# A change to a kernel

A Trainium2 kernel in Tile. Each change is traced through the code before it is run; then its result is given, and at the end why.

## The inputs

From the reference program:

~~~python
D_MODEL = 1024
BATCH = 1
SEQ = 256
DEPTH = 2
CHUNK = 64
D_MIX = D_MODEL
CONV_GROUPS = 8
CONV_GROUP_DIM = 64
W_CONV = CONV_GROUPS * CONV_GROUP_DIM
CONV_K = 3
LRU_HEADS = 8
LRU_HEAD_DIM = 64
W_LRU = LRU_HEADS * LRU_HEAD_DIM
LRU_CONV_K = 4
RG_C = 8.0
D_IN_TOT = 3 * W_CONV + 2 * W_LRU
D_FF = 3584
N_EXPERTS = 8
TOP_K = 2
N_DENSE = (DEPTH + 1) // 2
N_MOE = DEPTH // 2
EPS = 1e-6
kernel_name = "hybrid_shortconv_rglru_moe_trunk"
_drawn_inputs = setup_inputs
def setup_inputs(seed: int = 0) -> dict:
    key = jax.random.key(seed)
    ks = jax.random.split(key, 24)
    f32 = jnp.float32
    nrm = lambda k, shape, fan_in: jax.random.normal(k, shape, f32) * (fan_in ** -0.5)
    u = jax.random.uniform(ks[11], (DEPTH, W_LRU), f32, minval=0.9, maxval=0.999)
    a0 = u ** (1.0 / RG_C)
    lam = jnp.log(a0) - jnp.log1p(-a0)
    return {
        "x": jax.random.normal(ks[0], (BATCH, SEQ, D_MODEL), f32),
        "norm_mix": 1.0 + 0.02 * jax.random.normal(ks[1], (DEPTH, D_MODEL), f32),
        "norm_ffn": 1.0 + 0.02 * jax.random.normal(ks[2], (DEPTH, D_MODEL), f32),
        "norm_final": 1.0 + 0.02 * jax.random.normal(ks[3], (D_MODEL,), f32),
        "w_in": nrm(ks[4], (DEPTH, D_MODEL, D_IN_TOT), D_MODEL),
        "conv_w": nrm(ks[5], (DEPTH, CONV_K, W_CONV), CONV_K),
        "lru_conv_w": nrm(ks[6], (DEPTH, LRU_CONV_K, W_LRU), LRU_CONV_K),
        "lru_conv_b": 0.02 * jax.random.normal(ks[7], (DEPTH, W_LRU), f32),
        "lru_wa": nrm(ks[8], (DEPTH, LRU_HEADS, LRU_HEAD_DIM, LRU_HEAD_DIM), LRU_HEAD_DIM),
        "lru_ba": 0.02 * jax.random.normal(ks[9], (DEPTH, W_LRU), f32),
        "lru_wx": nrm(ks[10], (DEPTH, LRU_HEADS, LRU_HEAD_DIM, LRU_HEAD_DIM), LRU_HEAD_DIM),
        "lru_bx": 0.02 * jax.random.normal(ks[12], (DEPTH, W_LRU), f32),
        "lru_lambda": lam,
        "w_out": nrm(ks[13], (DEPTH, D_MIX, D_MODEL), D_MIX),
        "ffn_w_gate": nrm(ks[14], (N_DENSE, D_MODEL, D_FF), D_MODEL),
        "ffn_w_up": nrm(ks[15], (N_DENSE, D_MODEL, D_FF), D_MODEL),
        "ffn_w_down": nrm(ks[16], (N_DENSE, D_FF, D_MODEL), D_FF),
        "w_router": nrm(ks[17], (N_MOE, D_MODEL, N_EXPERTS), D_MODEL),
        "moe_w_gate": nrm(ks[18], (N_MOE, N_EXPERTS, D_MODEL, D_FF), D_MODEL),
        "moe_w_up": nrm(ks[19], (N_MOE, N_EXPERTS, D_MODEL, D_FF), D_MODEL),
        "moe_w_down": nrm(ks[20], (N_MOE, N_EXPERTS, D_FF, D_MODEL), D_FF),
    }
def setup_inputs(seed=0):
    import zlib
    import numpy as np
    out = dict(_drawn_inputs(seed))
    spreads = {}
    factors = {'norm_final': 8.996, 'lru_ba': 26.99, 'lru_bx': 8.0}
    for name, (base, spread) in spreads.items():
        noise = np.random.default_rng([zlib.crc32(name.encode()), seed]).standard_normal(out[name].shape)
        drawn = base * np.exp(spread * noise) if base else spread * noise
        out[name] = __import__('jax').numpy.asarray(drawn.astype(out[name].dtype))
    for name, factor in factors.items():
        out[name] = (out[name] * factor).astype(out[name].dtype)
    return out
~~~

## The kernel

This version passes the check below. Lines that stand in the diff are not repeated here, as marked.

~~~python
from contextlib import ExitStack
import concourse.bass as bass
import concourse.tile as tile
from concourse import mybir
from concourse._compat import with_exitstack
F32 = mybir.dt.float32
F16 = mybir.dt.float16
I32 = mybir.dt.int32
AF = mybir.ActivationFunctionType
OP = mybir.AluOpType
PSUM = bass.MemoryType.PSUM
P = 128
T = 256
D = 1024
KD = D // P
NE = 8
NG = 14
CAP = 96
EPS = 1e-6
SX = 16.0
SY = 4.0
# ... lines 22 to 29 stand in the diff
                  ("bx", 8), ("lam", 8), ("wr", 64)):
    _SMALL[_name] = (_n, _n + _w)
    _n += _w
NSMALL = _n
@with_exitstack
def trunk(ctx: ExitStack, tc: tile.TileContext, x, w, small, gates, last, out):
    nc = tc.nc
    V, S, PE, G = nc.vector, nc.scalar, nc.tensor, nc.gpsimd
    const = ctx.enter_context(tc.tile_pool(name="const", bufs=1))
    rawp = ctx.enter_context(tc.tile_pool(name="rawp", bufs=RAW))
    spl = ctx.enter_context(tc.tile_pool(name="spl", bufs=SPLIT))
    wk = ctx.enter_context(tc.tile_pool(name="wk", bufs=1))
    pp = ctx.enter_context(tc.tile_pool(name="pp", bufs=4, space=PSUM))
    def t4(n, shape=(P, 4, T), dt=F32, **kw):
        return wk.tile(list(shape), dt, name=n, tag=n, **kw)
    def mm(shape=(P, 2, T), dt=F32):
        return pp.tile(list(shape), dt, name="mm", tag="mm", bufs=4)
    def acc(shape=(P, 2, T), dt=F32):
        return pp.tile(list(shape), dt, name="acc", tag="acc", bufs=4)
    xT = t4("xT", (P, KD, T))
    for k in range(0, KD, 2):
        nc.sync.dma_start(xT[:, k:k + 2], x[:, k:k + 2])
    sm = const.tile([P, NSMALL], F32, name="sm")
    nc.sync.dma_start(sm, small)
    par = {n: sm[:, a:b] for n, (a, b) in _SMALL.items()}
    raw, parts = {}, {}
    state = {"loaded": 0, "split": 0}
    NT = w.shape[0]
    def load(upto):
# ... lines 59 to 71 stand in the diff
            i = state["split"]
            load(i + 1)
# ... lines 74 to 82 stand in the diff
    identf = const.tile([P, P], F32, name="identf")
    V.tensor_scalar(identf, jp, 0.0, None, op0=OP.is_equal)
    onesf = const.tile([P, 1], F32, name="onesf")
    V.memset(onesf, 1.0)
    nsp = const.tile([P, 8], F32, name="nsp")
    psp = const.tile([P, 8], F32, name="psp")
    lws = const.tile([P, 32], F32, name="lws")
    wrg = const.tile([P, KD, NE], F32, name="wrg")
    def constants():
        lam = par["lam"]
        lt = const.tile([P, 6, 8], F32, name="lt")
        V.tensor_scalar(lt[:, 0], lam, -1.0, None, op0=OP.mult)
        V.tensor_tensor(lt[:, 1], lam, lt[:, 0], op=OP.min)
        S.activation(lt[:, 2], lt[:, 1], AF.Exp)
        V.tensor_scalar(lt[:, 3], lt[:, 2], 2.0, None, op0=OP.add)
        V.reciprocal(lt[:, 3], lt[:, 3])
        V.tensor_tensor(lt[:, 2], lt[:, 2], lt[:, 3], op=OP.mult)
        V.tensor_tensor(lt[:, 3], lt[:, 2], lt[:, 2], op=OP.mult)
        V.tensor_scalar(lt[:, 4], lt[:, 3], 1.0 / 17.0, None, op0=OP.mult)
        for k in range(7, 0, -1):
            V.scalar_tensor_tensor(lt[:, 4], lt[:, 4], 1.0 / (2 * k + 1), lt[:, 3], op0=OP.add, op1=OP.mult)
        V.scalar_tensor_tensor(lt[:, 4], lt[:, 4], 1.0, lt[:, 2], op0=OP.add, op1=OP.mult)
        V.tensor_scalar(lt[:, 5], lt[:, 0], 0.0, 4.0, op0=OP.max, op1=OP.mult)
        V.scalar_tensor_tensor(psp, lt[:, 4], 8.0, lt[:, 5], op0=OP.mult, op1=OP.add)
        V.scalar_tensor_tensor(psp, lt[:, 4], 8.0, psp, op0=OP.mult, op1=OP.add)
        V.scalar_tensor_tensor(psp, lt[:, 5], 1.0, psp, op0=OP.mult, op1=OP.add)
        V.tensor_scalar(nsp, psp, -1.0, None, op0=OP.mult)
        V.tensor_tensor(wrg, par["wr"].rearrange("p (k e) -> p k e", k=KD),
                        par["nf"][:, 8:16, None].to_broadcast([P, KD, NE]), op=OP.mult)
    nrm = {}
    def squares(ssq, sqs):
# ... lines 114 to 124 stand in the diff
        S.activation(sd, sd, AF.Sqrt)
        V.reciprocal(r, sd)
        return r, sd
    def spread(cols, o):
        for c in range(2):
            PE.transpose(o[:, c * P:(c + 1) * P], cols[:, c:c + 1].to_broadcast([P, P]), identf)
    def limited(sd):
        sdl = wk.tile([P, 2], F32, name="sdl", bufs=2)
        rl = wk.tile([P, 2], F32, name="rl", bufs=2)
        V.tensor_scalar(sdl, sd, 1.0 / (8.0 * SX), None, op0=OP.max)
        V.reciprocal(rl, sdl)
        o = mm((P, T))
        spread(rl, o)
        rs = wk.tile([P, T], F32, name="rs", bufs=2)
# ... lines 139 to 158 stand in the diff
        for k in range(KD):
            chunk(h, k, gcol, o)
        nrm["rr"] = None
        return h, sd
    def residual(accs, gcol):
        sqs = [t4("uc"), t4("r")]
        h = t4("h", (P, 2, KD, T), F16)
        for d in range(KD):
            V.scalar_tensor_tensor(xT[:, d], accs[d // 2][:, d % 2], OUT_SCALE, xT[:, d], op0=OP.mult, op1=OP.add)
            chunk(h, d, gcol, nrm["rs"])
            S.activation(sqs[d // 4][:, d % 4], xT[:, d], AF.Square)
        got = {}
# ... lines 171 to 177 stand in the diff
        def finish():
            o = acc((P, T))
            spread(got["q"], o)
            nrm["rr"] = wk.tile([P, T], F32, name="rr", bufs=2)
            S.activation(nrm["rr"], o, AF.Copy)
            return got["sd"]
        return h, sums, finish
# ... lines 185 to 193 stand in the diff
        pos["t"] += n
        return list(range(i, i + n))
    def proj(h, look):
        (i,) = take()
        split(i + 1)
        wt = parts.pop(i)
        o = mm()
        for k in range(KD):
            for c in range(2):
                mm3(o[:, c], wt, slice(k * 256 + c * P, k * 256 + (c + 1) * P), h[:, 0, k], h[:, 1, k],
                    start=(k == 0 and c == 0), stop=(k == KD - 1))
        split(i + 1 + look)
        return o
    def mixer(l, h, sums, finish, later):
        deferred = sums is not None
        cw = par["cw"][:, l * 12:(l + 1) * 12].rearrange("p (j k) -> p j k", j=4)
        lw = (par["lw"] if deferred else lws)[:, l * 16:(l + 1) * 16].rearrange("p (j k) -> p j k", j=4)
        col = lambda n, j: par[n][:, l * 4 + j:l * 4 + j + 1]
        us = [proj(h, 2) for s in range(2)]
        if deferred:
            sums()
        gs = [proj(h, 2)]
        sd = finish()
        rr = nrm["rr"]
        uc = t4("uc")
        for s in range(2):
            o = us[s]
            if rr is not None:
                u = t4(("cs", "a")[s], (P, 2, T))
                V.tensor_tensor(u, o, both(rr), op=OP.mult)
                o = u
            for c in range(2):
                j = 2 * s + c
                S.activation(uc[:, j], o[:, c], AF.Identity, scale=lw[:, j, 3:4], bias=col("lb", j))
                for d in range(1, 4):
                    V.scalar_tensor_tensor(uc[:, j, d:], o[:, c, :T - d], lw[:, j, 3 - d:4 - d], uc[:, j, d:],
                                           op0=OP.mult, op1=OP.add)
        gs.append(proj(h, 2))
        later(sd)
        ge = t4("ge")
        for s in range(2):
            o = gs[s]
            sl = slice(2 * s, 2 * s + 2)
            if rr is not None:
                V.tensor_tensor(ge[:, sl], o, both(rr), op=OP.mult)
                S.activation(ge[:, sl], ge[:, sl], AF.Gelu_apprx_tanh)
            else:
                S.activation(ge[:, sl], o, AF.Gelu_apprx_tanh, scale=IN_SCALE)
# ... lines 242 to 254 stand in the diff
            sl = slice(2 * s, 2 * s + 2)
            if rr is not None:
                V.tensor_tensor(cs[:, sl], o, both(rr2), op=OP.mult)
# ... lines 258 to 263 stand in the diff
            S.activation(th[:, j], r[:, j], AF.Tanh, scale=psp[:, l * 4 + j:l * 4 + j + 1])
        a2 = t4("r")
        S.activation(a2, a, AF.Square)
        V.tensor_tensor(ig, ig, uc, op=OP.mult)
        V.scalar_tensor_tensor(th, a2, 1.0, th, op0=OP.add, op1=OP.mult)
        V.memset(a[:, :, 0:1], 0.0)
        S.activation(th, th, AF.Sqrt)
        c_gate(1)
        V.tensor_tensor(th, th, ig, op=OP.mult)
        flat = lambda t: t.rearrange("p j t -> p (j t)")
        hs = t4("uc")
        V.tensor_tensor_scan(flat(hs), flat(a), flat(th), 0.0, op0=OP.mult, op1=OP.add)
        yb = wk.tile([P, 2, 4, T], F16, name="yb", tag="ge")
        yf = t4("r")
        V.scalar_tensor_tensor(yf, hs, SY, ge, op0=OP.mult, op1=OP.mult)
        S.activation(yb[:, 0], yf, AF.Copy)
        V.tensor_tensor(yb[:, 1], yf, yb[:, 0], op=OP.subtract)
        cv, co = t4("ig"), t4("a")
        for s in range(2):
            o = proj(h, 2)
            V.tensor_tensor(cv[:, 2 * s:2 * s + 2], o, cs[:, 2 * s:2 * s + 2], op=OP.mult)
            for j in (2 * s, 2 * s + 1):
                S.activation(co[:, j], cv[:, j], AF.Copy, scale=cw[:, j, 2:3])
                for d in range(1, 3):
                    V.scalar_tensor_tensor(co[:, j, d:], cv[:, j, :T - d], cw[:, j, 2 - d:3 - d], co[:, j, d:],
                                           op0=OP.mult, op1=OP.add)
            if rr is not None:
                V.tensor_tensor(co[:, 2 * s:2 * s + 2], co[:, 2 * s:2 * s + 2], both(rr), op=OP.mult)
        ya = t4("th")
        yc = wk.tile([P, 2, 4, T], F16, name="yc", tag="cs")
        b_scale = SY if rr is not None else SY * IN_SCALE
        for s in range(2):
            o = proj(h, 2)
            sl = slice(2 * s, 2 * s + 2)
            V.scalar_tensor_tensor(ya[:, sl], o, b_scale, co[:, sl], op0=OP.mult, op1=OP.mult)
            S.activation(yc[:, 0, sl], ya[:, sl], AF.Copy)
            V.tensor_tensor(yc[:, 1, sl], ya[:, sl], yc[:, 0, sl], op=OP.subtract)
        accs = [acc() for _ in range(4)]
        for n, kk in enumerate((4, 6, 0, 2)):
            (i,) = take()
            split(i + 1)
            wt = parts.pop(i)
            order = [(q, d) for q in range(2) for d in range(KD)]
            if n == 3:
                order = [(q, d) for d in range(KD) for q in range(2)]
            for q, d in order:
                y, k = (yb, kk + q - 4) if kk >= 4 else (yc, kk + q)
                mm3(accs[d // 2][:, d % 2], wt, slice(q * D + d * P, q * D + (d + 1) * P), y[:, 0, k], y[:, 1, k],
                    start=(n == 0 and q == 0 and d % 2 == 0), stop=(n == 3 and q == 1))
            split(i + 3)
        return accs
    def gate_up(ig, iu, h, n, between=None):
        if isinstance(iu, int):
            split(iu + 1)
        wts = [parts.pop(ig), parts.pop(iu)]
        if 4 * n <= 512:
            banks = [mm((P, 2, 2, n))]
            o = [[banks[0][:, a, c] for c in range(2)] for a in range(2)]
            first = {(0, 0)}
        else:
            banks = [mm((P, 2, n)) for _ in range(2)]
            o = [[banks[c][:, a] for c in range(2)] for a in range(2)]
            first = {(0, 0), (0, 1)}
        for a in range(2):
            for k in range(KD):
                for c in range(2):
                    mm3(o[a][c], wts[a], slice(k * 256 + c * P, k * 256 + (c + 1) * P), h(0, k), h(1, k),
                        start=(k == 0 and (a, c) in first), stop=(k == KD - 1))
# ... lines 332 to 349 stand in the diff
            V.tensor_tensor(hd[:, 1, sl], hf, hd[:, 0, sl], op=OP.subtract)
        return hd
    def ffn(l, h, sums, finish, later):
        hh = lambda part, k: h[:, part, k]
        accs = []
        def down(g, i, hd):
            split(i + 1)
            wt = parts.pop(i)
            if g == 0:
                accs.extend(acc() for _ in range(4))
            order = [(c, d) for c in range(2) for d in range(KD)]
            if g == NG - 1:
                order = [(c, d) for d in range(KD) for c in range(2)]
# ... lines 363 to 368 stand in the diff
            banks = gate_up(ig, iu, hh, T, finish if g == 1 else None)
            split(idn + 1 + 3)
            if g == 0:
                sums()
# ... lines 373 to 381 stand in the diff
        while waiting:
            down(*waiting.pop(0))
        return accs
    def moe(l, accs):
        base = pos["t"]
        gcol = par["nf"][:, l * 8:(l + 1) * 8]
        B = lambda n, *s, dt=F32: wk.tile([P, *s], dt, name=n)
        half = D // 2
# ... lines 390 to 413 stand in the diff
        V.tensor_tensor(above, lj, le, op=OP.is_gt)
        V.tensor_tensor(same, lj, le, op=OP.is_equal)
        V.tensor_tensor(same, same, earlier[:, None].to_broadcast([P, 2, NE, NE]), op=OP.mult)
        V.tensor_tensor(above, above, same, op=OP.add)
        rk, sel = B("rk", 2, NE), B("sel", 2, NE)
        V.tensor_reduce(rk, above, axis=mybir.AxisListType.X, op=OP.add)
        V.tensor_scalar(sel, rk, 2.0, None, op0=OP.is_lt)
        cnt = mm((P, 2, NE))
        PE.matmul(cnt[:, 0], upto, sel[:, 0], start=True, stop=True, skip_group_check=True)
        PE.matmul(cnt[:, 1], onesq, sel[:, 0], start=False, stop=False, skip_group_check=True)
        PE.matmul(cnt[:, 1], upto, sel[:, 1], start=False, stop=True, skip_group_check=True)
        slot = B("slot", 2, NE)
        V.tensor_tensor(slot, cnt, sel, op=OP.mult)
        rS = B("rS", 2)
        V.tensor_tensor(rS, ss[:, 0], ss[:, 1], op=OP.add)
        V.tensor_scalar(rS, rS, 1.0 / (D * SX * SX), EPS / (SX * SX), op0=OP.mult, op1=OP.add)
        S.activation(rS, rS, AF.Sqrt)
        V.reciprocal(rS, rS)
        def gather(e):
            oh = wk.tile([P, 2, CAP], F32, name="oh", tag="rs", bufs=2)
# ... lines 434 to 448 stand in the diff
            return he
        hes = {0: gather(0)}
        mx, ex, sv = B("mx", 2), B("ex", 2, NE), B("sv", 2)
        V.tensor_reduce(mx, lg, axis=mybir.AxisListType.X, op=OP.max)
        V.tensor_tensor(ex, lg, mx[:, :, None].to_broadcast([P, 2, NE]), op=OP.subtract)
        for c in range(2):
            V.tensor_scalar(ex[:, c], ex[:, c], rS[:, c:c + 1], 1.0 / SX, op0=OP.mult, op1=OP.mult)
        S.activation(ex, ex, AF.Exp)
        V.tensor_tensor(ex, ex, sel, op=OP.mult)
        V.tensor_reduce(sv, ex, axis=mybir.AxisListType.X, op=OP.add)
        V.reciprocal(sv, sv)
        comb = B("comb", 2, NE)
        V.tensor_tensor(comb, ex, sv[:, :, None].to_broadcast([P, 2, NE]), op=OP.mult)
        most, mx1, mxi = B("most", NE), B("mx1", 1), B("mxi", 1, dt=I32)
        total = mm((P, NE))
        for c in range(2):
            PE.matmul(total, onesq, sel[:, c], start=(c == 0), stop=(c == 1))
        V.tensor_copy(most, total)
        V.tensor_reduce(mx1, most, axis=mybir.AxisListType.X, op=OP.max)
        V.tensor_copy(mxi, mx1)
        sgt = {}
# ... lines 470 to 476 stand in the diff
            S.activation(sgt[e], o, AF.Copy)
        steps = [(e, g) for e in range(NE) for g in range(NG)]
        eaccs = {}
        yt = t4("xT", (P, 2, D))
        def down(e, g, i, hd):
            split(i + 1)
            wt = parts.pop(i)
            if g == 0:
                eaccs[e] = [acc((CAP, half)) for _ in range(2)]
# ... lines 486 to 496 stand in the diff
        def combine(e, ye):
            for c in range(2):
                for q in range(2):
                    o = mm((P, half))
                    sl = slice(q * half, (q + 1) * half)
                    PE.matmul(o, sgt[e][:, c * P:(c + 1) * P], ye[:, sl], start=True, stop=True)
                    V.tensor_tensor(yt[:, c, sl], o, (xt if e == 0 else yt)[:, c, sl], op=OP.add)
        before, ready = None, None
        for e, g in steps:
            ig, iu, idn = take(3)
            he = hes[e]
            banks = gate_up(ig, iu, lambda part, k: he[:, k, part], CAP)
            split(idn + 1 + 3)
            if g == 3:
# ... lines 511 to 517 stand in the diff
            if before is not None:
                down(*before)
# ... lines 520 to 525 stand in the diff
        with tc.If(longest > CAP):
# ... lines 527 to 535 stand in the diff
                    PE.matmul(o, xt[:, c, k * P:(k + 1) * P], dg, start=True, stop=True)
                    cs = slice(c * P, (c + 1) * P)
                    S.activation(h[:, 0, k, cs], o, AF.Copy, scale=gcol[:, k:k + 1])
                    V.scalar_tensor_tensor(h[:, 1, k, cs], o, gcol[:, k:k + 1], h[:, 0, k, cs], op0=OP.mult,
                                           op1=OP.subtract)
            hh = lambda part, k: h[:, part, k]
            for e in range(NE):
                with tc.For_i(0, NG, 1) as g:
                    for n in range(3):
                        r = rawp.tile([P, 2048], F32, name="raw")
                        at = g * 3 + (base + e * NG * 3 + n)
# ... lines 547 to 553 stand in the diff
                            o = mm((P, half))
# ... lines 555 to 561 stand in the diff
                                                   op1=OP.add)
        return yt
    def routing_constants():
        V.tensor_scalar(upto, jp, 0.0, None, op0=OP.is_ge)
        V.memset(onesq, 1.0)
        G.iota(earlier, pattern=[[1, NE], [-1, NE]], base=0, channel_multiplier=0, allow_small_or_imprecise_dtypes=True)
        V.tensor_scalar(earlier, earlier, 0.0, None, op0=OP.is_gt)
        G.iota(iota1, pattern=[[1, CAP]], base=1, channel_multiplier=0, allow_small_or_imprecise_dtypes=True)
    upto = const.tile([P, P], F32, name="upto")
    onesq = const.tile([P, P], F32, name="onesq")
    earlier = const.tile([P, NE, NE], F32, name="earlier")
    iota1 = const.tile([P, CAP], F32, name="iota1")
    nm, nf = par["nm"], par["nf"]
    h, sd = first_norm(nm[:, 0:8])
    V.tensor_scalar(lws, par["lw"], IN_SCALE, None, op0=OP.mult)
    def later0(sd):
        constants()
        limited(sd)
    accs = mixer(0, h, None, lambda: sd, later0)
    h, sums, finish = residual(accs, nf[:, 0:8])
    def later1():
        routing_constants()
# ... lines 584 to 605 stand in the diff
    tiles = []
    def mix(l):
        a = w_in[l].reshape(KD, P, 5, 2, 256)[:, :, [3, 4, 0, 2, 1]]
        tiles.append(a.transpose(2, 3, 1, 0, 4).reshape(10, P, 2048))
        b = w_out[l].reshape(4, 2, P, D)[[2, 3, 0, 1]]
        tiles.append(b.transpose(0, 2, 1, 3).reshape(4, P, 2048))
    def swiglu(wg, wu, wd):
        n = wg.shape[0]
        a = [m.reshape(n, KD, P, NG, 256).transpose(0, 3, 2, 1, 4).reshape(n, NG, 1, P, 2048) for m in (wg, wu)]
        a.append(wd.reshape(n, NG, 2, P, D).transpose(0, 1, 3, 2, 4).reshape(n, NG, 1, P, 2048))
        tiles.append(np.concatenate(a, axis=2).reshape(n * NG * 3, P, 2048))
    mix(0)
    swiglu(f("ffn_w_gate"), f("ffn_w_up"), f("ffn_w_down"))
    mix(1)
    swiglu(f("moe_w_gate")[0], f("moe_w_up")[0], f("moe_w_down")[0])
    return np.concatenate(tiles, axis=0)
def _layout(np, inputs):
    a = lambda n: np.asarray(inputs[n])
    cols = lambda m: m.reshape(-1, P).T
    conv = lambda m: m.reshape(2, -1, 4, P).transpose(3, 0, 2, 1).reshape(P, -1)
    small = np.concatenate([
        cols(a("norm_mix")), cols(a("norm_ffn")), cols(a("norm_final")), conv(a("conv_w")), conv(a("lru_conv_w")),
        cols(a("lru_conv_b")), cols(a("lru_ba")), cols(a("lru_bx")), cols(a("lru_lambda")),
        a("w_router")[0].reshape(KD, P, NE).transpose(1, 0, 2).reshape(P, -1),
    ], axis=1)
    gates = np.zeros((P, 2, 2, 4, P), a("lru_wa").dtype)
    for n, name in enumerate(("lru_wa", "lru_wx")):
        m = a(name).reshape(2, 4, 2, 64, 64)
        for s in range(2):
            gates[s * 64:(s + 1) * 64, :, n, :, s * 64:(s + 1) * 64] = m[:, :, s].transpose(2, 0, 1, 3)
    x = a("x")[0].reshape(T, KD, P).transpose(2, 1, 0)
    return {"x": x, "w": _stream(np, inputs), "small": small, "gates": gates, "last": a("norm_final")}
def kernel(**inputs):
    import numpy as np
    import concourse.bacc as bacc
    from concourse.bass_utils import run_bass_kernel_spmd
    nc = bacc.Bacc("TRN2", target_bir_lowering=False, num_devices=1)
    arrays, args = {}, []
    for name, v in _layout(np, inputs).items():
        v = np.ascontiguousarray(v)
        arrays[f"in_{name}"] = v
        args.append(nc.dram_tensor(f"in_{name}", v.shape, mybir.dt.from_np(v.dtype), kind="ExternalInput").ap())
    args.append(nc.dram_tensor("out_0", (T, D), F32, kind="ExternalOutput").ap())
    with tile.TileContext(nc) as tc:
        trunk(tc, *args)
    r = run_bass_kernel_spmd(nc, [arrays], core_ids=[0])
    return r.results[0]["out_0"].reshape(1, T, D)
~~~

## The check

Each version is built for the chip and then run in the instruction-level simulator with its race detector on. The run must end, and the outputs must be finite and agree with the reference within bounds. A version can fail by a data race, a semaphore race, a deadlock, NaN or inf, wrong values, a read of memory that it has not written, or a refusal by the build. The simulator fills memory that was never written with NaN and refuses most reads of bytes that still belong to an earlier tile. Tile gives a tile its slot at its first write; tiles of one tag take their slots in the order in which the code first writes them, while other ready work may be reordered; a deadlock over slots is found when the kernel is built.

## Change 1, to the kernel above

~~~diff
--- before.py
+++ after.py
@@ -22,8 +22,10 @@
 SW = 256.0
 IN_SCALE = 1.0 / (SX * SW)
 OUT_SCALE = 1.0 / (SY * SW)
-RAW = 8
-SPLIT = 8
+RAW = 9
+SPLIT = 9
+MOE = 28 + 3 * NG
+SPARE = (("gw", "ig"), ("th", "cs"))
 _SMALL = {}
 _n = 0
 for _name, _w in (("nm", 16), ("nf", 16), ("nl", 8), ("cw", 24), ("lw", 32), ("lb", 8), ("ba", 8),
@@ -59,13 +61,23 @@
         while state["loaded"] < min(upto, NT):
             i = state["loaded"]
             t = rawp.tile([P, 2048], F32, name="raw")
-            nc.sync.dma_start(t, w[i])
+            for sl in pieces(i):
+                nc.sync.dma_start(t[:, sl], w[i][:, sl])
             raw[i] = t
             state["loaded"] += 1
+    def pieces(i):
+        n = 2 if i in (0, NT - 1) else 1
+        return [slice(j * 2048 // n, (j + 1) * 2048 // n) for j in range(n)]
     def split_tile(i, r):
-        hl = spl.tile([P, 2, 2048], F16, name="hl")
-        S.activation(hl[:, 0], r, AF.Copy, scale=SW)
-        V.scalar_tensor_tensor(hl[:, 1], r, SW, hl[:, 0], op0=OP.mult, op1=OP.subtract)
+        at = (i - MOE) % (SPLIT + len(SPARE)) - SPLIT if isinstance(i, int) and i >= MOE else -1
+        if at >= 0:
+            hl = [wk.tile([P, 2048], F16, name=f"part{j}", tag=SPARE[at][j]) for j in range(2)]
+        else:
+            t = spl.tile([P, 2, 2048], F16, name="hl")
+            hl = [t[:, 0], t[:, 1]]
+        for sl in pieces(i):
+            S.activation(hl[0][:, sl], r[:, sl], AF.Copy, scale=SW)
+            V.scalar_tensor_tensor(hl[1][:, sl], r[:, sl], SW, hl[0][:, sl], op0=OP.mult, op1=OP.subtract)
         parts[i] = hl
     def split(upto):
         while state["split"] < min(upto, NT):
@@ -74,9 +86,12 @@
             split_tile(i, raw.pop(i))
             state["split"] += 1
             load(i + 1 + RAW)
+    def gate_weights(l):
+        t = t4("gw", (P, 2, 4, P))
+        nc.sync.dma_start(t, gates[:, l])
+        return t
     load(4)
-    gw = t4("gw", (P, 2, 2, 4, P))
-    nc.sync.dma_start(gw, gates)
+    gw = {0: gate_weights(0)}
     load(RAW)
     jp = const.tile([P, P], I32, name="jp")
     G.iota(jp, pattern=[[1, P]], base=0, channel_multiplier=-1)
@@ -114,11 +129,12 @@
         V.tensor_tensor(sqs[0], sqs[0], sqs[1], op=OP.add)
         V.tensor_tensor(sqs[0][:, 0:2], sqs[0][:, 0:2], sqs[0][:, 2:4], op=OP.add)
         V.tensor_tensor(ssq, sqs[0][:, 0], sqs[0][:, 1], op=OP.add)
-    def rows(ssq):
+    def rows(sqs):
         ms = acc((P, 2))
-        for c in range(2):
-            PE.matmul(ms[:, c:c + 1], ssq[:, c * P:(c + 1) * P], onesf, start=(c == 0), stop=(c == 1),
-                      skip_group_check=True)
+        for n, sq in enumerate(sqs):
+            for c in range(2):
+                PE.matmul(ms[:, c:c + 1], sq[:, c * P:(c + 1) * P], onesf, start=(n == 0 and c == 0),
+                          stop=(n == len(sqs) - 1), skip_group_check=True)
         sd = wk.tile([P, 2], F32, name="sd", bufs=2)
         r = wk.tile([P, 2], F32, name="rn", bufs=2)
         V.tensor_scalar(sd, ms, 1.0 / (D * SX * SX), EPS / (SX * SX), op0=OP.mult, op1=OP.add)
@@ -139,20 +155,15 @@
         S.activation(rs, o, AF.Copy)
         nrm["rs"], nrm["sdl"] = rs, sdl
     def chunk(h, k, gcol, scale):
-        xs = wk.tile([P, T], F32, name="xs", bufs=3)
+        xs = wk.tile([P, T], F32, name="xs", bufs=2)
         V.scalar_tensor_tensor(xs, xT[:, k], gcol[:, k:k + 1], scale, op0=OP.mult, op1=OP.mult)
         S.activation(h[:, 0, k], xs, AF.Copy)
         V.tensor_tensor(h[:, 1, k], xs, h[:, 0, k], op=OP.subtract)
     def first_norm(gcol):
         sqs = [t4("uc"), t4("ge")]
-        ssq = wk.tile([P, T], F32, name="ssq")
         for k in range(KD):
             S.activation(sqs[k // 4][:, k % 4], xT[:, k], AF.Square)
-            if k == 1:
-                V.tensor_tensor(ssq, sqs[0][:, 0], sqs[0][:, 1], op=OP.add)
-            elif k > 1:
-                V.tensor_tensor(ssq, ssq, sqs[k // 4][:, k % 4], op=OP.add)
-        r, sd = rows(ssq)
+        r, sd = rows([sqs[k // 4][:, k % 4] for k in range(KD)])
         o = mm((P, T))
         spread(r, o)
         h = t4("h", (P, 2, KD, T), F16)
@@ -171,7 +182,7 @@
         def sums():
             ssq = wk.tile([P, T], F32, name="ssq")
             squares(ssq, sqs)
-            r, sd = rows(ssq)
+            r, sd = rows([ssq])
             q = wk.tile([P, 2], F32, name="q", bufs=2)
             V.scalar_tensor_tensor(q, r, IN_SCALE, nrm["sdl"], op0=OP.mult, op1=OP.mult)
             got["q"], got["sd"] = q, sd
@@ -185,9 +196,9 @@
     def both(row):
         return row[:, None, :].to_broadcast([P, 2, T])
     def mm3(o, wt, cols, a_hi, a_lo, start, stop):
-        PE.matmul(o, wt[:, 0, cols], a_hi, start=start, stop=False, skip_group_check=True)
-        PE.matmul(o, wt[:, 0, cols], a_lo, start=False, stop=False, skip_group_check=True)
-        PE.matmul(o, wt[:, 1, cols], a_hi, start=False, stop=stop, skip_group_check=True)
+        PE.matmul(o, wt[0][:, cols], a_hi, start=start, stop=False, skip_group_check=True)
+        PE.matmul(o, wt[0][:, cols], a_lo, start=False, stop=False, skip_group_check=True)
+        PE.matmul(o, wt[1][:, cols], a_hi, start=False, stop=stop, skip_group_check=True)
     pos = {"t": 0}
     def take(n=1):
         i = pos["t"]
@@ -242,13 +253,6 @@
         if rr is not None:
             rr2 = wk.tile([P, T], F32, name="rr2")
             V.tensor_tensor(rr2, rr, rr, op=OP.mult)
-        r, ig = t4("r"), t4("ig")
-        for j in range(4):
-            o = mm()
-            for a in range(2):
-                PE.matmul(o[:, a], gw[:, l, a, j], uc[:, j], start=(a == 0), stop=True, skip_group_check=True)
-            S.activation(r[:, j], o[:, 0], AF.Sigmoid, bias=col("ba", j))
-            S.activation(ig[:, j], o[:, 1], AF.Sigmoid, bias=col("bx", j))
         cs = t4("cs")
         def c_gate(s):
             o = proj(h, 2)
@@ -258,6 +262,13 @@
             else:
                 S.activation(cs[:, sl], o, AF.Copy, scale=IN_SCALE * IN_SCALE)
         c_gate(0)
+        r, ig = t4("r"), t4("ig")
+        for j in range(4):
+            o = mm()
+            for a in range(2):
+                PE.matmul(o[:, a], gw[l][:, a, j], uc[:, j], start=(a == 0), stop=True, skip_group_check=True)
+            S.activation(r[:, j], o[:, 0], AF.Sigmoid, bias=col("ba", j))
+            S.activation(ig[:, j], o[:, 1], AF.Sigmoid, bias=col("bx", j))
         a, th = t4("a"), t4("th")
         for j in range(4):
             S.activation(a[:, j], r[:, j], AF.Exp, scale=nsp[:, l * 4 + j:l * 4 + j + 1])
@@ -332,18 +343,17 @@
             if a == 0 and between is not None:
                 between()
         return banks
-    def hidden(banks, n, rr=None):
-        hd = wk.tile([P, 2, 2, n], F16, name="hd", tag="hd", bufs=3)
+    def hidden(banks, n, hd, rr=None, tags=("ssq", "rr2")):
         for b, bank in enumerate(banks):
-            shape = list(bank.shape[:1]) + list(bank.shape[2:])
-            scale = IN_SCALE
             if rr is not None:
                 gu = wk.tile([P, 2, T], F32, name="gu", tag=("uc", "ge")[b])
                 V.tensor_tensor(gu, bank, both(rr), op=OP.mult)
-                bank, scale = gu, 1.0
-            sg = wk.tile(shape, F32, name="sg", tag="sg", bufs=2)
+                bank, scale, sg, hf = gu, 1.0, gu[:, 0], gu[:, 1]
+            else:
+                shape = list(bank.shape[:1]) + list(bank.shape[2:])
+                scale = IN_SCALE
+                sg, hf = [wk.tile(shape, F32, name=f"sg{i}", tag=t) for i, t in enumerate(tags)]
             S.activation(sg, bank[:, 0], AF.Silu, scale=scale)
-            hf = wk.tile(shape, F32, name="hf", tag="hf", bufs=2)
             V.scalar_tensor_tensor(hf, bank[:, 1], scale * SY, sg, op0=OP.mult, op1=OP.mult)
             sl = slice(0, 2) if len(banks) == 1 else b
             S.activation(hd[:, 0, sl], hf, AF.Copy)
@@ -363,6 +373,8 @@
             for c, d in order:
                 mm3(accs[d // 2][:, d % 2], wt, slice(c * D + d * P, c * D + (d + 1) * P), hd[:, 0, c], hd[:, 1, c],
                     start=(g == 0 and c == 0 and d % 2 == 0), stop=(g == NG - 1 and c == 1))
+        def space(g):
+            return wk.tile([P, 2, 2, T], F16, name="hd", tag=("cs", "a", "th")[g % 3])
         waiting = []
         for g in range(NG):
             ig, iu, idn = take(3)
@@ -373,9 +385,9 @@
                 held = (banks, idn)
                 continue
             if g == 1:
-                waiting.append((0, held[1], hidden(held[0], T, nrm["rr"])))
+                waiting.append((0, held[1], hidden(held[0], T, space(0), nrm["rr"])))
                 later()
-            hd = hidden(banks, T, nrm["rr"])
+            hd = hidden(banks, T, space(g), nrm["rr"])
             waiting.append((g, idn, hd))
             if 0 < g < NG - 1:
                 down(*waiting.pop(0))
@@ -390,24 +402,24 @@
         xt = wk.tile([P, 2, D], F32, name="xt", tag="h")
         logit = mm((P, 2, NE))
         ss = B("ss", 2, 2)
-        tr = {}
         for d in range(KD):
             V.scalar_tensor_tensor(xT[:, d], accs[d // 2][:, d % 2], OUT_SCALE, xT[:, d], op0=OP.mult, op1=OP.add)
             for c in range(2):
                 PE.matmul(logit[:, c], xT[:, d, c * P:(c + 1) * P], wrg[:, d], start=(d == 0 and c == 0),
                           stop=(d == KD - 1), skip_group_check=True)
-            if d % 4 == 0:
-                tr = {c: acc((P, half)) for c in range(2)}
-            for c in range(2):
-                PE.transpose(tr[c][:, d % 4 * P:(d % 4 + 1) * P], xT[:, d, c * P:(c + 1) * P], identf)
-            if d % 4 == 3:
-                q = d // 4
-                for c in range(2):
-                    S.activation(xt[:, c, q * half:(q + 1) * half], tr[c], AF.Copy)
-                    junk = t4(("cs", "th")[c], (P, half))
-                    S.activation(junk, xt[:, c, q * half:(q + 1) * half], AF.Square, accum_out=ss[:, q, c:c + 1])
         lg = B("lg", 2, NE)
         V.tensor_copy(lg, logit)
+        for q in range(2):
+            for c in range(2):
+                tr = acc((P, half))
+                for z in range(4):
+                    PE.transpose(tr[:, z * P:(z + 1) * P], xT[:, 4 * q + z, c * P:(c + 1) * P], identf)
+                junk = t4(("uc", "ge")[c], (P, half))
+                S.activation(junk, tr, AF.Square, accum_out=ss[:, q, c:c + 1])
+                if q == 0:
+                    V.tensor_copy(xt[:, c, q * half:(q + 1) * half], tr)
+                else:
+                    S.activation(xt[:, c, q * half:(q + 1) * half], tr, AF.Copy)
         above, same = B("above", 2, NE, NE), B("same", 2, NE, NE)
         lj = lg[:, :, None, :].to_broadcast([P, 2, NE, NE])
         le = lg[:, :, :, None].to_broadcast([P, 2, NE, NE])
@@ -434,15 +446,15 @@
             for c in range(2):
                 V.tensor_scalar(oh[:, c], iota1, slot[:, c, e:e + 1], rS[:, c:c + 1], op0=OP.is_equal, op1=OP.mult)
             he = wk.tile([P, KD, 2, CAP], F16, name="he", tag=("uc", "ge")[e % 2])
-            for q in range(2):
-                o = mm((P, 4, CAP))
-                for z in range(4):
-                    k = 4 * q + z
+            for q in range(4):
+                o = mm((P, 2, CAP))
+                for z in range(2):
+                    k = 2 * q + z
                     for c in range(2):
                         PE.matmul(o[:, z], xt[:, c, k * P:(k + 1) * P], oh[:, c], start=(z == 0 and c == 0),
                                   stop=(c == 1), skip_group_check=True)
-                for z in range(4):
-                    k = 4 * q + z
+                for z in range(2):
+                    k = 2 * q + z
                     S.activation(he[:, k, 0], o[:, z], AF.Copy, scale=gcol[:, k:k + 1])
                     V.scalar_tensor_tensor(he[:, k, 1], o[:, z], gcol[:, k:k + 1], he[:, k, 0], op0=OP.mult,
                                            op1=OP.subtract)
@@ -470,7 +482,7 @@
         def scatter_weights(e):
             o = mm((CAP, T))
             for c in range(2):
-                sg = wk.tile([P, CAP], F32, name="sgw", tag="xs", bufs=3)
+                sg = wk.tile([P, CAP], F32, name="sgw", bufs=2)
                 V.tensor_scalar(sg, iota1, slot[:, c, e:e + 1], comb[:, c, e:e + 1], op0=OP.is_equal, op1=OP.mult)
                 PE.transpose(o[:, c * P:(c + 1) * P], sg, identf)
             sgt[e] = wk.tile([CAP, T], F32, name="sgt", tag="rr", bufs=2)
@@ -486,11 +498,11 @@
             for c in range(2):
                 for part, wpart in ((0, 0), (0, 1), (1, 0)):
                     for q in range(2):
-                        PE.matmul(eaccs[e][q], hd[:, part, c], wt[:, wpart, c * D + q * half:c * D + (q + 1) * half],
+                        PE.matmul(eaccs[e][q], hd[:, part, c], wt[wpart][:, c * D + q * half:c * D + (q + 1) * half],
                                   start=(g == 0 and c == 0 and part == 0 and wpart == 0),
                                   stop=(g == NG - 1 and c == 1 and part == 1), skip_group_check=True)
         def evacuate(e):
-            ye = wk.tile([CAP, D], F32, name="ye", tag=("r", "ig")[e % 2])
+            ye = wk.tile([CAP, D], F32, name="ye", tag="r")
             for q in range(2):
                 S.activation(ye[:, q * half:(q + 1) * half], eaccs[e][q], AF.Copy, scale=OUT_SCALE)
             return ye
@@ -511,7 +523,7 @@
                 scatter_weights(e)
             if g == 11 and e + 1 < NE:
                 hes[e + 1] = gather(e + 1)
-            hd = hidden(banks, CAP)
+            hd = hidden(banks, CAP, wk.tile([P, 2, 2, CAP], F16, name="hdm", tag="xs", bufs=2))
             if ready is not None:
                 combine(*ready)
                 ready = None
@@ -520,6 +532,9 @@
                 if before[1] == NG - 1:
                     ready = (before[0], evacuate(before[0]))
             before = (e, g, idn, hd)
+        ready = B("ready", 1)
+        V.tensor_scalar(ready, before[3][:, 1, 1, 0:1], 0.0, 1.0, op0=OP.mult, op1=OP.add)
+        S.activation(ready, ready, AF.Sqrt)
         down(*before)
         combine(NE - 1, evacuate(NE - 1))
         longest = nc.values_load(mxi[0:1, 0:1], min_val=0, max_val=T)
@@ -527,9 +542,9 @@
             over = B("over", 2, NE)
             V.tensor_scalar(over, slot, float(CAP), OUT_SCALE, op0=OP.is_gt, op1=OP.mult)
             V.tensor_tensor(over, over, comb, op=OP.mult)
-            h = wk.tile([P, 2, KD, T], F16, name="hall", tag="gw")
-            for c in range(2):
-                dg = t4("th", (P, P))
+            h = spl.tile([P, 2, KD, T], F16, name="hall", tag="hl")
+            for c in range(2):
+                dg = t4("uc", (P, P))
                 V.tensor_scalar(dg, identf, rS[:, c:c + 1], None, op0=OP.mult)
                 for k in range(KD):
                     o = mm((P, P))
@@ -547,7 +562,7 @@
                         nc.sync.dma_start(r, w[bass.ds(at, 1)].rearrange("o p c -> (o p) c"))
                         split_tile(("spill", n), r)
                     banks = gate_up(("spill", 0), ("spill", 1), hh, T)
-                    hd = hidden(banks, T)
+                    hd = hidden(banks, T, wk.tile([P, 2, 2, T], F16, name="hds", tag="gw"), tags=("uc", "ge"))
                     wt = parts.pop(("spill", 2))
                     for c in range(2):
                         for q in range(2):
@@ -555,7 +570,7 @@
                             for z in range(2):
                                 for n, (part, wpart) in enumerate(((0, 0), (0, 1), (1, 0))):
                                     PE.matmul(o, hd[:, part, z, c * P:(c + 1) * P],
-                                              wt[:, wpart, z * D + q * half:z * D + (q + 1) * half],
+                                              wt[wpart][:, z * D + q * half:z * D + (q + 1) * half],
                                               start=(z == 0 and n == 0), stop=(z == 1 and n == 2))
                             sl = slice(q * half, (q + 1) * half)
                             V.scalar_tensor_tensor(yt[:, c, sl], o, over[:, c, e:e + 1], yt[:, c, sl], op0=OP.mult,
@@ -584,22 +599,29 @@
         limited(nrm["sd1"])
     def finish1():
         nrm["sd1"] = finish()
+    gw[1] = gate_weights(1)
     accs = ffn(0, h, sums, finish1, later1)
     h, sums, finish = residual(accs, nm[:, 8:16])
     accs = mixer(1, h, sums, finish, lambda sd: None)
     gl = t4("a", (P, D))
     nc.sync.dma_start(gl, last.partition_broadcast(P))
     yt = moe(1, accs)
+    half = D // 2
+    fs = wk.tile([P, 2, 2], F32, name="fs")
+    fr = wk.tile([P, 2], F32, name="fr")
     for c in range(2):
-        junk = t4(("cs", "th")[c], (P, D))
-        fs = wk.tile([P, 1], F32, name="fs", bufs=2)
-        S.activation(junk, yt[:, c], AF.Square, accum_out=fs)
-        V.tensor_scalar(fs, fs, 1.0 / D, EPS, op0=OP.mult, op1=OP.add)
-        S.activation(fs, fs, AF.Sqrt)
-        V.reciprocal(fs, fs)
+        for q in range(2):
+            junk = t4(("cs", "th")[q], (P, half))
+            S.activation(junk, yt[:, c, q * half:(q + 1) * half], AF.Square, accum_out=fs[:, c, q:q + 1])
+        V.tensor_tensor(fr[:, c:c + 1], fs[:, c, 0:1], fs[:, c, 1:2], op=OP.add)
+        V.tensor_scalar(fr[:, c:c + 1], fr[:, c:c + 1], 1.0 / D, EPS, op0=OP.mult, op1=OP.add)
+        S.activation(fr[:, c:c + 1], fr[:, c:c + 1], AF.Sqrt)
+        V.reciprocal(fr[:, c:c + 1], fr[:, c:c + 1])
         ot = t4(("uc", "ge")[c], (P, D))
-        V.scalar_tensor_tensor(ot, yt[:, c], fs, gl, op0=OP.mult, op1=OP.mult)
-        nc.sync.dma_start(out[c * P:(c + 1) * P], ot)
+        for q in range(2):
+            sl = slice(q * half, (q + 1) * half)
+            V.scalar_tensor_tensor(ot[:, sl], yt[:, c, sl], fr[:, c:c + 1], gl[:, sl], op0=OP.mult, op1=OP.mult)
+            nc.sync.dma_start(out[c * P:(c + 1) * P, sl], ot[:, sl])
 def _stream(np, inputs):
     f = lambda n: np.ascontiguousarray(inputs[n], dtype=None)
     w_in, w_out = f("w_in"), f("w_out")
~~~

### Trace

1. Diff, in order.
- RAW and SPLIT go from 8 to 9. `MOE = 28 + 3 * NG` and `SPARE` are new.
- `load` and `split_tile` work in `pieces`. Parts become a pair `hl[0]`, `hl[1]`, sometimes in `wk` tags gw/ig or th/cs.
- `gw` becomes one tile per layer, 4096 B instead of 8192.
- `rows` takes a list and accumulates in PSUM. `first_norm` drops `ssq`. `xs` has 2 buffers.
- `mm3` indexes the pair. The gate matmuls move behind `c_gate(0)`.
- `hidden` receives `hd`. `sg`/`hf` lie in `gu`, in ssq/rr2, or in uc/ge. Tags hd, sg and hf go.
- ffn uses `space(g)`. moe moves its transposes after the logits, and `gather` uses four banks of `(P, 2, CAP)`.
- `sgw` has its own tag, `ye` uses only r, and `hdm` uses xs. A `ready` tile precedes the last `down`.
- Spill: `hall` goes to hl, `dg` to uc, `hds` to gw.
- `gw[1]` is loaded before ffn. The final norm and output run by halves.

2. Tile indices. The mixers have 14 tiles each and ffn 42, so moe begins at 70 = `MOE`. NT = 70 + 336 = 406. `at >= 0` holds where (i - 70) % 11 is 9 or 10: 79, 80, 90, 91, and so on. Mixer 1's final `split(i + 3)` with i = 69 stops below 72, so no spare part is written in the mixer. At moe step 2, idn = 78 and `split(82)` writes 79 in gw/ig and 80 in th/cs.

3. Are those tags idle by then? `gw[1]` was last read by mixer 1's gate matmuls. `cv` (ig), `ya` (th) and `yc` (cs) end in mixer 1. In moe, junk now uses uc/ge, he uses uc/ge, ye uses r, and `gl` uses a. Each part takes 2048 × 2 = 4096 B, the tag's size. Nothing live shares them.

4. Could slots deadlock? Step s splits up to tile 75+3s. The hl sequence has nine of each eleven indices, so the slot predecessor is 64+3s, as it is for the spares. The oldest tile still unread is idn of step s-1, 69+3s. The predecessor's readers stand earlier in the code. At the entry to moe, 70 follows 61, nine back, while the lookahead is three. In ffn at g=1 the live parts are b+2 to b+8, seven of nine. The last step, s=111, caps at 406. Raw: `load(i + 1 + RAW)` leaves i+1 to i+9 live, nine tiles, after r of i was consumed. No cycle.

5. Pieces. Tile 0 and tile 405 are halved at 1024, and both halves are loaded, scaled and subtracted. A tuple ("spill", n) is not in `(0, NT - 1)`, so it has one piece, and `isinstance` sends it to spl. The operands `wt[0][:, cols]` select [P,128], as before. The moe `down` and the spill matmul were changed too. The `parts.pop` of ffn's `down` is in an omitted line, but its use is through `mm3`.

6. Gate weights: the array is (P, l, n, j, P), so `gates[:, l]` is (P,2,4,P) and `gw[l][:, a, j]` is right. `gw[1]` is written after mixer 0's reads in code order and read only in mixer 1; its DMA waits for PE reads whose operands were already loaded.

7. `rows`: does the second column accumulate onto junk? At n=0, c=0, start clears the bits of the whole bank. At n=0, c=1 the write without start finds clear bits and overwrites. Later n add in both columns. By the Trainium skill's page on PSUM this is the legal idiom for one bank and quadrant. Eight squares sum to what `ssq` held. The list `[ssq]` reproduces the old case.

8. Moved gate block: `take` order is unchanged because the gate matmuls take no tile. `cs` is first written after `u` in tag cs was consumed by the uc loop. `uc` is complete. With us two and gs two, the next `mm` slot is us[0]'s, already read. `rr2` is written before `c_gate(0)`.

9. `hidden` in ffn: `sg` is `gu[:, 0]`, with Silu in place, elementwise. `hf` is `gu[:, 1]`, read and written by the same elementwise instruction. Two SBUF inputs start at partition 0. `finish` runs within gate_up of g=1, so rr is set for both hidden calls. `space`: g=0 cs, 1 a, 2 th, 3 cs again; hd(0) was read by `down` at g=1, and hd(12), hd(13) are in cs... 12%3=0 is cs, 13%3=1 is a. Distinct. The mixer's yc in cs was read by its output matmuls.

10. `hidden` in moe: 4·96 = 384 gives one bank, so `sg0` is [P,2,96], 768 B in a 1024 B tag. ssq and rr2 ended in mixer 1. hdm(s) needs the slot of hdm(s-2), read by `down` in step s-1. `chunk` and hdm both say bufs=2.

11. moe head. `tr = acc(...)` wants slots of `accs`, all read in the d loop above. Four transposes fill columns 0 to 511; each may clear bits but not data. Square reads `tr` itself and each `ss[:, q, c]` is written once. `xt` is filled by VectorE for q=0 and ScalarE for q=1, both before gather, and covers all four halves. VectorE and ScalarE share the `tr` bank; Tile orders same-bank accesses of two engines. Gather: q to 3, k = 2q+z covers 0 to 7, start only at z=0, c=0, and z=1 overwrites cleared bits.

12. `ye` in one slot: evacuated at (e+1, 0), combined at (e+1, 1), and next needed 14 steps later. The new `ready` tile reads `before[3][:, 1, 1, 0:1]`, written by the last hidden call and alive until `down(*before)`; finite times 0 plus 1 gives 1. The name `ready` is no longer used for its old meaning after the loop.

13. Spill. `hall` is 2·8·256·2 = 8192 B, one hl slot. Each loop body needs three more; would rotation ask for hall's slot? Slots come from a free pool, so eight others serve. dg in uc comes after he(6); `sg0`, `hf` in uc/ge follow he(7) and dg. hds is 2048 B in gw, whose last part (398) was read before.

14. Space in bytes. raw and spl: 2·73728 = 147456. const: sm 768, jp 512, identf 512, onesf/nsp/psp 96, lws 128, wrg 256, lt 192, upto 512, onesq 512, earlier 256, iota1 384, together 4128. wk: xT 8192; gw, uc, ge, r, ig, a, th, cs 32768; h 8192; rs and rr 4096; ssq and rr2 2048; xs 2048; sgw 768; the five small pairs 320; routing tiles about 1800, fs, fr and ready included. That is about 60232. Total about 211816 against about 208 KiB. It fits by about 1 KiB. The balance against the old version is +16384 - 4096 - 1024 - 6144 - 4096 + 768, about 1.8 KiB more. An omitted allocation could narrow this; none is indicated by the printed names.

15. Final: `fs` [P,2,2] gets four accumulations, and `fr` adds the two halves, divides by D and inverts. `gl` in a was not overwritten in moe. Junk in cs/th follows the last parts there. Each output half is written before its own DMA, and the four DMAs cover `out` once.

16. Weighing: no fault is established. The riskiest access is part 79 written into gw/ig while earlier tenants could live; `at = (i - MOE) % (SPLIT + len(SPARE)) - SPLIT` together with `split(idn + 1 + 3)` closes it. The remaining doubt is the narrow SBUF margin, which would appear as a build refusal. The forecast is a pass.

Verdict before the run: it passes the check (chance of passing: 84 in 100).

### Result

The version passed the check.

## Why change 1 passed

A near version deadlocked:

~~~text
DeadlockException: Deadlock detected!
Tile hds_20086 (needed by I-19888, BassTileConditionalBlock from kernel.py::541) is waiting for a slot of tag 'a' of pool 'wk' (bufs=1); all of that tag's slots are held by a_4529.
If the tiles on a line above must be live at the same time, raise bufs= for their tag or give some of them another tag.
  line 671, in kernel: with tile.TileContext(nc) as tc:
~~~

From that version to this one:

~~~diff
--- before.py
+++ after.py
@@ -563,5 +563,5 @@
                         split_tile(("spill", n), r)
                     banks = gate_up(("spill", 0), ("spill", 1), hh, T)
-                    hd = hidden(banks, T, wk.tile([P, 2, 2, T], F16, name="hds", tag="a"), tags=("uc", "ge"))
+                    hd = hidden(banks, T, wk.tile([P, 2, 2, T], F16, name="hds", tag="gw"), tags=("uc", "ge"))
                     wt = parts.pop(("spill", 2))
                     for c in range(2):
~~~

The spill path could most easily have broken at `hds`, which is allocated inside `with tc.If(longest > CAP):`. Its tag has one slot, so the last tenant must be finished before the conditional block.

This version writes `name="hds", tag="gw"`. The last tenant of gw is part 398 (398 - 70 = 328, and 328 % 11 = 9). It is the `iu` tile of step 109, and that step's `gate_up` reads it before the block.

The near version differs only in `tag="a"`. Its message says that `hds_20086` waits for tag 'a' with `bufs=1`, held by `a_4529`. The message does not name the variable, but the holder is likely `gl = t4("a", (P, D))`. That tile is loaded before `yt = moe(1, accs)` and read by the final `V.scalar_tensor_tensor(ot[:, sl], ...)` after moe returns. The slot comes free only after those reads, which follow a block that itself needs the slot.

The deciding rule comes from the message: a tile waits for a slot of its tag, and tiles live together need more `bufs` or another tag. The build found the cycle, so the near version gave no program. The pass settles nothing about the chip.

The trace in hindsight. Step 13 decided it, with "hds is 2048 B in gw, whose last part (398) was read before". Step 15 adds that `gl` stays in a. Step 16 ranked part 79 as riskiest instead, an access that also holds.

Step 4 overcounts in "the live parts are b+2 to b+8, seven of nine": the `gate_up` of g=1 has popped and read b+3 and b+4 before `split(idn + 1 + 3)`, so five are live. The margin is larger than stated.

Step 5 is false in "The `parts.pop` of ffn's `down` is in an omitted line": `wt = parts.pop(i)` is printed in that function.

Step 8 is false for mixer 0 in "the next `mm` slot is us[0]'s": `later0` calls `limited`, whose `o = mm((P, T))` comes first, so `c_gate(0)` takes the sixth tile, after us[1]'s. Both are already read.

The build's acceptance settles the space doubt of step 14; its sum recounts to 211816 of about 212,800 bytes, about 1,000 left, with the routing tiles estimated.

To carry over. When a tile first written inside a conditional block moves to a tag with one slot, list that tag's last tenant and check that its final read stands before the block, not after it.
